# A change to a kernel

A Trainium2 kernel in Tile for eight cores. Each change is traced through the code before it is run; then its result is given, and at the end why.

## The inputs

From the reference program:

~~~python
D_MODEL = 2048
BATCH = 1
SEQ = 256
DEPTH = 2
CHUNK = 64
Q_BLOCK = 128
SB_HEADS = 6
SB_HEAD_DIM = 128
SB_WIDTH = SB_HEADS * SB_HEAD_DIM
SSM_WIDTH = D_MODEL // 4
SSM_GROUP = 16
SSM_GROUPS = SSM_WIDTH // SSM_GROUP
SSM_STATE = 64
DSA_HEADS = 6
DSA_HEAD_DIM = 128
DSA_WIDTH = DSA_HEADS * DSA_HEAD_DIM
IDX_HEADS = 16
IDX_DIM = 64
DSA_MAX_TOPK = 256
REL_BUCKETS = 32
REL_MAX_DIST = 128
D_MIX = SB_WIDTH + SSM_WIDTH + DSA_WIDTH
D_FF = 5504
CONV_WIDTH = 3
N_MOD = 6
LN_EPS = 1e-5
DEEPNORM_ALPHA = (2 * DEPTH) ** 0.25
DEEPNORM_BETA = (8 * DEPTH) ** -0.25
IN_SIZES = (SB_WIDTH, SB_WIDTH, SB_WIDTH, SSM_WIDTH, DSA_WIDTH, DSA_WIDTH, DSA_WIDTH,
            IDX_HEADS * IDX_DIM, IDX_DIM, IDX_HEADS)
IN_COLS = sum(IN_SIZES)
IN_SPLIT_POINTS = tuple(int(s) for s in np.cumsum(IN_SIZES)[:-1])
kernel_name = "hybrid_sb_s5_dsa_deepnorm_adaln_trunk"
~~~

The reference program's inputs, by name, type and shape, before any split over the cores:

~~~text
x: bfloat16 [1, 256, 2048]
c: bfloat16 [1, 2048]
w_ada: bfloat16 [2, 2048, 12288]
b_ada: bfloat16 [2, 12288]
w_in: bfloat16 [2, 2048, 6224]
w_out: bfloat16 [2, 2048, 2048]
ssm_a_re: bfloat16 [2, 32, 64]
ssm_a_im: bfloat16 [2, 32, 64]
ssm_log_dt: bfloat16 [2, 32]
ssm_b_re: bfloat16 [2, 32, 64, 16]
ssm_b_im: bfloat16 [2, 32, 64, 16]
ssm_c_re: bfloat16 [2, 32, 16, 64]
ssm_c_im: bfloat16 [2, 32, 16, 64]
ssm_d: bfloat16 [2, 32, 16]
w_glu: bfloat16 [2, 512, 512]
b_glu: bfloat16 [2, 512]
rel_bias: bfloat16 [32, 6]
ln1_g: bfloat16 [2, 2048]
ln1_b: bfloat16 [2, 2048]
w_up: bfloat16 [2, 2048, 11008]
conv_w: bfloat16 [2, 3, 11008]
conv_b: bfloat16 [2, 11008]
w_down: bfloat16 [2, 5504, 2048]
ln2_g: bfloat16 [2, 2048]
ln2_b: bfloat16 [2, 2048]
~~~

## The kernel

This version passes the check below. Parts that the changes do not touch are left out, as marked.

~~~python
import math
from itertools import islice
import ml_dtypes
import numpy as np
import concourse.bass as bass
from concourse import mybir
BF = mybir.dt.bfloat16
F32 = mybir.dt.float32
AF = mybir.ActivationFunctionType
OP = mybir.AluOpType
AX = mybir.AxisListType
SYNC = mybir.DependencyInfo(mybir.DependencyClass.Sync, mybir.DependencyReason.DATA)
P = 128
T = 256
D = 2048
KT = 16
NFF = 688
NEG = -1e30
ALPHA = 4.0 ** 0.25
SC = 128 ** -0.5
EPS = 1e-5
MAGIC = 12582912.0
CORE = ("core_a", "core_b", "hbm")
GROUPS = [list(range(8))]
Q_OFF = dict(sbq=0, sbk=768, sbv=1536, ssm=2304, dq=2816, dk=3584, dv=4352, iq=5120, ik=6144, iw=6208)
# ... lines 26 to 39 left out
def _bucket(rel):
    n = abs(rel)
    b = n if n < 8 else 8 + sum(n >= x for x in (12, 16, 23, 32, 46, 64, 91))
    return b + (16 if rel > 0 else 0)
def _consts():
# ... lines 45 to 56 left out
    tau = np.tile(np.arange(T, dtype=np.float32)[None], (P, 1))
# ... lines 58 to 69 left out
    own = np.zeros((8, P, P), np.float32)
    pc = np.zeros((8, P, 513), np.float32)
# ... lines 72 to 80 left out
def kernel(tc, ins, outs):
    nc = tc.nc
    pe, dve, act, pool, sp = nc.tensor, nc.vector, nc.scalar, nc.gpsimd, nc.sync
    pid = nc.partition_id()
# ... lines 85 to 87 left out
    own_d = nc.inline_tensor(own_np, "cst_own")
    pc_d = nc.inline_tensor(pc_np, "cst_pc")
    def within(v, hi):
        return nc.s_assert_within(v, 0, hi, skip_runtime_bounds_check_because="the core index is in range(8)")
    head = within(pid - (pid >= 6) - (pid >= 7) * (pid - 6), 5)
    isx = pid >= 6
    bias_scr = nc.dram_tensor("bias_scr", [P, 511], BF)
    def coll(out, in_, stream, **pat):
        with tc.collective(replica_groups=GROUPS, shared_outs=[out], sems=1, stream=stream) as cc:
            inc = cc.remote_dma_broadcast_einops(out, in_, remote_sem=cc.sems[0], **pat)
            cc.wait_inc(cc.sems[0], inc, acquire=[out])
    with (
        tc.sbuf_pool(name="cst", bufs=1) as cst,
        tc.sbuf_pool(name="wts", bufs=1) as wp,
        tc.sbuf_pool(name="work", bufs=1) as wk,
        tc.psum_pool(name="ps", bufs=1) as psp,
        nc.allow_non_contiguous_dma(reason="small parameter loads"),
    ):
        def psum(shape=(P, 512), dtype=F32, tag="mm", name="psmm"):
            return psp.tile(list(shape), dtype, tag=tag, bufs=4 if tag == "mm" else 2, name=name)
        def ptr(shape, dtype=BF):
            return psp.tile(list(shape), dtype, tag="tr", bufs=2, name="pstr")
        def tt(o, a, b, op, eng=dve):
            eng.tensor_tensor(o, a, b, op)
        c16 = cst.tile([16, 128], BF, name="c16")
        sp.dma_start(out=c16[:], in_=ins["c"][0].rearrange("(k p) -> k p", p=128))
        rbc = cst.tile([32, 1], BF, name="rbc")
        pool.dma_start(out=rbc[:], in_=ins["rel_bias"][:, bass.ds(head, 1)])
        pc = cst.tile([P, 513], F32, name="pc")
        own = cst.tile([P, P], BF, name="own")
        cb = cst.tile([P, 1280], BF, name="cb")
        act.dma_start(out=cb[:], in_=cb_d[:, :])
        barow = cst.tile([12, 256], BF, name="barow")
        act.dma_start(out=barow[:], in_=ins["b_ada"][:, :].rearrange("l (m f) -> (l m) f", m=6)[:, bass.ds(pid * 256, 256)])
        ident, negu, negones = cb[:, 0:128], cb[:, 128:256], cb[:, 256:384]
        sbneg, onehot = cb[:, 384:768], cb[0:32, 768:1279]
        NB = 12
        chain = []
        def wdma(out, in_):
            i = sp.dma_start(out=out, in_=in_)
            if len(chain) >= 4:
                tc.add_manual_dep(i.ins, chain[-4].ins.name, SYNC, reason="bounded weight prefetch")
            chain.append(i)
        def cols(dst, src, off, n):
            parts = 4 if n >= 256 else 2
            kk = KT // parts
            for h in range(parts):
                wdma(dst[:, h * kk:(h + 1) * kk, :], src[h * kk * P:(h + 1) * kk * P, bass.ds(off, n)].rearrange("(k p) f -> p k f", p=P))
        def ld_ada(t, l, m):
            cols(t[:, :, 0:256], ins["w_ada"][l], pid * 256 + m * D, 256)
        def ld_win0(t, l):
            cols(t[:, :, 0:64], ins["w_in"][l], pid * 64 + Q_OFF["ssm"], 64)
            cols(t[:, :, 64:128], ins["w_in"][l], Q_OFF["ik"], 64)
        def ld_winq(t, l, half):
            for j, nm in enumerate((("dq", "dk"), ("sbq", "sbk"))[half]):
                base = Q_OFF[nm]
                off = pid * 128 + base + isx * (Q_OFF["iq"] + 128 * (2 * half + j) - base - 768) + (pid >= 7) * 384
                cols(t[:, :, 128 * j:128 * j + 128], ins["w_in"][l], within(off, 6208 - 128), 128)
        def ld_winv(t, l):
            cols(t[:, :, 0:128], ins["w_in"][l], head * 128 + Q_OFF["sbv"], 128)
            cols(t[:, :, 128:256], ins["w_in"][l], head * 128 + Q_OFF["dv"], 128)
            cols(t[:, :, 256:272], ins["w_in"][l], Q_OFF["iw"], 16)
        def ld_wout(t, l, i):
            f = t[:].rearrange("p k f -> p (k f)")
            if i == 0:
                wdma(out=f[:, 0:D], in_=ins["w_out"][l, bass.ds(head * 128, 128), :])
                wdma(out=f[:, D:2 * D], in_=ins["w_out"][l, bass.ds(head * 128 + 1280, 128), :])
            else:
                wdma(out=f[0:64, 0:D], in_=ins["w_out"][l, bass.ds(pid * 64 + 768, 64), :])
        def ld_wup(t, l, i):
            src = ins["w_up"][l]
            if i < 4:
                cols(t[:, :, 0:256], src, pid * NFF + (i // 2) * 256 + (i % 2) * 5504, 256)
            elif i == 4:
                cols(t[:, :, 0:128], src, pid * NFF + 512, 128)
                cols(t[:, :, 128:256], src, pid * NFF + 512 + 5504, 128)
            else:
                cols(t[:, :, 0:48], src, pid * NFF + 640, 48)
                cols(t[:, :, 48:112], src, pid * NFF + 6128, 64)
        def ld_wdn(t, l, i):
            f = t[:].rearrange("p k f -> p (k f)")
            src = ins["w_down"][l]
            for j in range(2):
                k = 2 * i + j
                n = P if k < 5 else 48
                wdma(out=f[0:n, j * D:(j + 1) * D], in_=src[k * P:k * P + n, :])
        stream = []
        for l in range(2):
            if l == 0:
                stream += [(("ada", 0, m), ld_ada, (0, m)) for m in (0, 1)]
            stream += [(("win", l, 0), ld_win0, (l,)), (("win", l, 1), ld_winq, (l, 0)), (("win", l, 2), ld_winq, (l, 1)), (("win", l, 3), ld_winv, (l,))]
            stream += [(("ada", l, m), ld_ada, (l, m)) for m in (2, 3, 4, 5)]
            stream += [(("wout", l, i), ld_wout, (l, i)) for i in range(2)]
            if l == 0:
                stream += [(("ada", 1, m), ld_ada, (1, m)) for m in (0, 1)]
            stream += [(("wup", l, i), ld_wup, (l, i)) for i in range(6)]
            stream += [(("wdn", l, i), ld_wdn, (l, i)) for i in range(3)]
        W = {}
        pos = dict(next=0, done=0)
        def fill(limit=99):
            while pos["next"] < min(len(stream), pos["done"] + NB, limit):
                key, fn, args = stream[pos["next"]]
                W[key] = wp.tile([P, KT, 272], BF, tag="w", bufs=NB, name="w_" + "_".join(map(str, key)))
                fn(W[key], *args)
                pos["next"] += 1
        def done(*key):
            assert stream[pos["done"]][0] == key, (stream[pos["done"]][0], key)
            pos["done"] += 1
            fill()
        fill(2)
        xin = [wk.tile([P, D], BF, tag=f"recv{m}", name=f"xin{m}") for m in range(2)]
# ... lines 199 to 201 left out
        cf = cst.tile([P, 572], F32, name="cf")
# ... lines 203 to 205 left out
        a_re = cst.tile([P, 4], BF, name="a_re")
        a_im = cst.tile([P, 4], BF, name="a_im")
        ldt = cst.tile([P, 4], BF, name="ldt")
        pool.dma_start(out=a_re[:], in_=ins["ssm_a_re"].rearrange("l (i g) p -> (g p) (l i)", i=2))
        pool.dma_start(out=a_im[:], in_=ins["ssm_a_im"].rearrange("l (i g) p -> (g p) (l i)", i=2))
        for g in range(2):
            src = ins["ssm_log_dt"]
            pool.dma_start(
                out=ldt[64 * g:64 * g + 64, :],
                in_=src[:, :].rearrange("l (i g) -> g (l i)", g=2)[g:g + 1, :].to_broadcast([64, 4]),
            )
        b_re = cst.tile([P, 4, 16], BF, name="b_re")
        b_im = cst.tile([P, 4, 16], BF, name="b_im")
        pool.dma_start(out=b_re[:], in_=ins["ssm_b_re"].rearrange("l (i g) p h -> (g p) (l i) h", i=2))
        pool.dma_start(out=b_im[:], in_=ins["ssm_b_im"].rearrange("l (i g) p h -> (g p) (l i) h", i=2))
        c_re = cst.tile([64, 2, 64], BF, name="c_re")
        c_im = cst.tile([64, 2, 64], BF, name="c_im")
        pool.dma_start(out=c_re[:], in_=ins["ssm_c_re"].rearrange("l g h p -> (g h) l p"))
        pool.dma_start(out=c_im[:], in_=ins["ssm_c_im"].rearrange("l g h p -> (g h) l p"))
        eps_t = cst.tile([P, 1], F32, name="eps_t")
        dve.memset(eps_t[:], EPS)
        mhalf = cst.tile([P, 1], F32, name="mhalf")
# ... lines 228 to 230 left out
        cond = cst.tile([P, KT], BF, name="cond")
        csg = cst.tile([P, KT], F32, name="csg")
        act.activation(csg[:], condp[:], AF.Tanh, scale=0.5)
        dve.scalar_tensor_tensor(csg[:], csg[:], 1.0, condp[:], OP.add, OP.mult)
        dve.tensor_scalar(cond[:], csg[:], 0.5, None, OP.mult)
        bap = ptr([P, 2, 12])
        for j in range(2):
            pe.transpose(bap[:, j, :], barow[:, j * P:(j + 1) * P], ident[0:12, 0:12])
        ba = cst.tile([P, 2, 12], F32, name="ba")
        dve.tensor_copy(ba[:], bap[:])
        modn = {l: cst.tile([P, 6, KT], F32, name=f"modn{l}") for l in range(2)}
        def ada(l, ms, stream):
            n = len(ms)
            ps = ptr([P, n * 2], F32)
            for i, m in enumerate(ms):
                w = W["ada", l, m]
                for j in range(2):
                    for k in range(KT):
                        pe.matmul(ps[:, 2 * i + j:2 * i + j + 1], lhsT=w[:, k, j * P:(j + 1) * P], rhs=cond[:, k:k + 1],
                                  start=(k == 0), stop=(k == KT - 1))
                done("ada", l, m)
            loc = cst.tile([P, n, 2], F32, name=f"mloc{l}{ms[0]}")
            dve.tensor_tensor(
                loc[:], ps[:].rearrange("p (m j) -> p m j", j=2),
                ba[:, :, l * 6 + ms[0]:l * 6 + ms[0] + n].rearrange("p j m -> p m j"), OP.add)
            allm = cst.tile([P, 8, n * 2], F32, name=f"mall{l}{ms[0]}")
            coll(allm[:], loc[:].rearrange("p m j -> p (m j)"), stream, repeat="R p f -> S p R f")
            for i, m in enumerate(ms):
                last = dve.tensor_scalar(
                    modn[l][:, m, :].rearrange("p (r j) -> p r j", j=2), allm[:, :, 2 * i:2 * i + 2],
                    0.0 if m in (0, 3) else 1.0, None, OP.add)
            return last
        gate0 = ada(0, [0, 1], "ada")
        u0 = [wk.tile([P, KT, P], BF, tag=f"ug{m}", name=f"u0{m}") for m in range(2)]
        xT = [wk.tile([P, KT, P], BF, tag=f"part{m}", name=f"xT{m}") for m in range(2)]
        for m in range(2):
            for k in range(0, KT, 4):
                tp = ptr([P, 4, P])
                for j in range(4):
# ... lines 270 to 274 left out
        for m in range(2):
            for k in range(KT):
                if k % 4 == 3:
                    act.activation(u0[m][:, k, :], xT[m][:, k, :], AF.Identity, scale=modn[0][:, 1, k:k + 1], bias=modn[0][:, 0, k:k + 1])
                else:
                    dve.tensor_scalar(u0[m][:, k, :], xT[m][:, k, :], modn[0][:, 1, k:k + 1], modn[0][:, 0, k:k + 1], OP.mult, OP.add)
        def late(eng, out, in_):
            i = eng.dma_start(out=out, in_=in_)
            tc.add_manual_dep(i.ins, gate0.ins.name, SYNC, reason="small loads behind the first exchange")
        dskb = cst.tile([64, 4], BF, name="dskb")
        late(pool, dskb[:, 0:2], ins["ssm_d"].rearrange("l g h -> (g h) l"))
        late(pool, dskb[:, 2:4], ins["b_glu"].rearrange("l f -> f l"))
        late(pool, pc[:], pc_d[bass.ds(pid, 1), :, :].rearrange("o p f -> (o p) f"))
        flag, adm = pc[:, 0:1], pc[0:16, 1:513].rearrange("p (m t) -> p m t", m=2)
        late(pool, own[:], own_d[bass.ds(pid, 1), :, :].rearrange("o p f -> (o p) f"))
        wglu = cst.tile([64, 2, 8, 64], BF, name="wglu")
        for l in range(2):
            late(pool, wglu[:, l], ins["w_glu"][l].rearrange("(r p) f -> p r f", p=64))
        lnrow = cst.tile([P, P], BF, name="lnrow")
        for t, nm in enumerate(("ln1_g", "ln1_b", "ln2_g", "ln2_b")):
            late(pool, lnrow[t * 32:(t + 1) * 32, :], ins[nm][:, :].rearrange("l (k p) -> (l k) p", p=P))
        cwT = []
        for l in range(2):
            cw = wk.tile([4, 11 * P], BF, tag=f"recv{l}", name=f"cw{l}")
            dve.memset(cw[:, 1328:1408], 0.0)
            for dst, off, n in ((0, 0, 640), (640, 5504, 640), (1280, 640, 48), (1344, 6144, 48)):
                late(pool, cw[0:3, dst:dst + n], ins["conv_w"][l][:, bass.ds(pid * NFF + off, n)])
                late(pool, cw[3:4, dst:dst + n], ins["conv_b"][l:l + 1, bass.ds(pid * NFF + off, n)])
            cwT.append(cw)
        def ct(name, shape=(P, 4)):
            return cst.tile(list(shape), F32, name=name)
        dt = ct("s_dt")
        act.activation(dt[:], ldt[:], AF.Exp)
        dtar, mag, th = ct("s_dtar"), ct("s_mag"), ct("s_th")
        tt(dtar[:], dt[:], a_re[:], OP.mult)
# ... lines 310 to 312 left out
        cosT = cst.tile([P, 4, T], BF, name="cosT")
        sinT = cst.tile([P, 4, T], BF, name="sinT")
        ab_re, ab_im = ct("s_abre"), ct("s_abim")
        TWO_PI = 6.2831845
        for li in range(4):
            ph = wk.tile([P, T], F32, tag=f"r{li % 2}", name="ph")
            dve.tensor_scalar(ph[:], tau, th[:, li:li + 1], None, OP.mult)
            for dst, one, shift in ((sinT, ab_im, 0.0), (cosT, ab_re, 0.25)):
                src = ph
                if shift:
                    src = wk.tile([P, T], F32, tag=f"sq{li % 2}", name="ph2")
                    dve.tensor_scalar(src[:], ph[:], shift, None, OP.add)
                rn = wk.tile([P, T], F32, tag=f"rl{li % 2}", name="rn")
                dve.tensor_scalar(rn[:], src[:], MAGIC, MAGIC, OP.add, OP.subtract)
                tt(rn[:], src[:], rn[:], OP.subtract)
                act.activation(dst[:, li, :], rn[:], AF.Sin, scale=TWO_PI)
                act.activation(one[:, li:li + 1], rn[:, 1:2], AF.Sin, scale=TWO_PI)
        tt(ab_re[:], ab_re[:], mag[:], OP.mult)
# ... lines 331 to 333 left out
        tt(tmp[:], a_im[:], a_im[:], OP.mult)
        tt(den[:], den[:], tmp[:], OP.add)
        dve.reciprocal(den[:], den[:])
        dve.tensor_scalar(nr[:], ab_re[:], -1.0, None, OP.add)
        tt(f_re[:], nr[:], a_re[:], OP.mult)
        tt(tmp[:], ab_im[:], a_im[:], OP.mult)
        tt(f_re[:], f_re[:], tmp[:], OP.add)
        tt(f_re[:], f_re[:], den[:], OP.mult)
        tt(f_im[:], ab_im[:], a_re[:], OP.mult)
# ... lines 343 to 345 left out
        bb = [cst.tile([P, 4, 16], F32, name=f"bb{r}") for r in range(2)]
        t16 = cst.tile([P, 4, 16], F32, name="t16")
# ... lines 348 to 353 left out
        tt(t16[:], b_re[:], fi_b, OP.mult)
        tt(bb[1][:], bb[1][:], t16[:], OP.add)
        bbT = cst.tile([64, 2, 2, 2, P], BF, name="bbT")
        cT = cst.tile([P, 2, 2, 3, 64], BF, name="cT")
        def ssm_setup(l):
            pb = ptr([64, 4, P])
            for r in range(2):
                bm = wk.tile([P, 2, 4, 16], BF, tag="bm", bufs=2, name="bm")
                for i in range(2):
                    tt(bm[:, i], bb[r][:, 2 * l + i, :].unsqueeze(1).to_broadcast([P, 4, 16]),
                       bmb[:, 4 * i:4 * i + 4].unsqueeze(2).to_broadcast([P, 4, 16]), OP.mult)
                    pe.transpose(pb[:, 2 * r + i, :], bm[:, i].rearrange("p g h -> p (g h)"), ident)
            dve.tensor_copy(bbT[:, l].rearrange("p r i f -> p (r i) f"), pb[:])
            pcx = ptr([P, 4, 64])
            for r, csrc in enumerate((c_re, c_im)):
                cm = wk.tile([64, 4, 64], BF, tag="cm", bufs=2, name="cm")
                tt(cm[:], csrc[:, l, :].unsqueeze(1).to_broadcast([64, 4, 64]),
                   bmc.unsqueeze(2).to_broadcast([64, 4, 64]), OP.mult)
                for i in range(2):
                    pe.transpose(pcx[:, 2 * r + i, :], cm[:, 2 * i:2 * i + 2, :].rearrange("p h f -> p (h f)"), ident[0:64, 0:64])
            dve.tensor_copy(cT[:, l, :, 0, :], pcx[:, 0:2, :])
            dve.tensor_scalar(cT[:, l, :, 1, :], pcx[:, 0:2, :], -1.0, None, OP.mult)
            dve.tensor_scalar(cT[:, l, :, 2, :], pcx[:, 2:4, :], -1.0, None, OP.mult)
        dsk = cst.tile([64, 4], F32, name="dsk")
        dve.tensor_copy(dsk[:, 0:2], dskb[:, 0:2])
        dve.tensor_scalar(dsk[:, 2:4], dskb[:, 2:4], 0.5, None, OP.mult)
        magt = []
        for l in range(2):
            mt = cst.tile([P, 2, P], F32, name=f"magt{l}")
            for i in range(2):
                pool.memset(mt[:, i, 0:1], 0.0)
                pool.tensor_scalar(mt[:, i, 1:P], tau[:, 1:P], 0.0, mag[:, 2 * l + i:2 * l + i + 1], OP.mult, OP.add)
            magt.append(mt)
        rbias = cst.tile([P, 2, T], BF, name="rbias")
        def bias_setup():
            rb32 = cst.tile([32, P], BF, name="rb32")
            dve.tensor_copy(rb32[:], rbc[:].to_broadcast([32, P]))
            bvp = psum()
            pe.matmul(bvp[:, 0:511], lhsT=rb32[:], rhs=onehot, start=True, stop=True)
            bv = wk.tile([P, 512], BF, tag="r0", name="bv")[:, 0:511]
            dve.tensor_copy(bv[:], bvp[:, 0:511])
            pool.dma_start(out=bias_scr[:, :], in_=bv[:])
            for qb in range(2):
                pool.dma_start(out=rbias[:, qb, :], in_=bass.AP(bias_scr, 255 - 128 * qb, [[510, P], [1, T]]))
        def conv_setup(l):
            pt = ptr([P, 11, 4])
            for i in range(11):
                pe.transpose(pt[:, i, :], cwT[l][:, i * P:(i + 1) * P], ident[0:4, 0:4])
            ctile = cst.tile([P, 11, 4], F32, name=f"cwT{l}")
            dve.tensor_copy(ctile[:], pt[:])
            dve.tensor_scalar(ctile[:, 5:10], ctile[:, 5:10], 0.5, None, OP.mult)
            dve.tensor_scalar(ctile[64:112, 10], ctile[64:112, 10], 0.5, None, OP.mult)
            cwT[l] = ctile
        lnT = cst.tile([P, 4, 2, KT], F32, name="lnT")
        def ln_setup():
            lnp = ptr([P, P])
            pe.transpose(lnp[:], lnrow[:], ident)
            dve.tensor_copy(lnT[:].rearrange("p t l k -> p (t l k)"), lnp[:])
        class U0:
            def __init__(self, t):
                self.t = t
            def natural(self, m):
                pass
            def rhs(self, k):
                return self.t[:, k, :]
            lhs = rhs
        class UG:
            def __init__(self, t):
                self.t = t
            def rhs(self, k):
                return self.t[:, :, (k % 2) * 8 + k // 2, :]
            def natural(self, m):
                self.n = wk.tile([P, KT, 8, 16], BF, tag=f"part{m}", name="unat")
                dve.tensor_copy(self.n[:].rearrange("p k r a -> p r k a"), self.t[:])
            def lhs(self, k):
                return self.n[:, (k % 2) * 8 + k // 2].rearrange("p r a -> p (r a)")
        def ln_rows(nm, l):
            t = cst.tile([P, T], BF, name=f"{nm}_{l}r")
            late(pool, t[:], bass.AP(ins[nm], l * D, [[T, 8], [0, 16], [1, T]]))
            return t
        xob = wk.tile([P, 2, T], BF, tag="az", name="xob")
        xv = ins["x"][0].rearrange("(m t) (q f) -> q m t f", m=2, q=8)
        for m in range(2):
            late(pool, xob[:, m, :], xv[:, m, bass.ds(pid * 16, 16), :])
        xa = []
        for m in range(2):
            t = wk.tile([P, T], F32, tag=f"xa{m}", bufs=2, name=f"xa{m}")
            dve.tensor_copy(t[:], xob[:, m, :])
            xa.append(t)
        def gate_rows(l, mod, name):
            g = wk.tile([P, 2, 8, 16], F32, tag="gexp", name="gexp")
            dve.tensor_copy(g[:], modn[l][:, mod, :].rearrange("p (q j) -> p j q", j=2).unsqueeze(3).to_broadcast([P, 2, 8, 16]))
            ps = psum([P, T])
            for j in range(2):
                pe.matmul(ps[:, j * P:(j + 1) * P], lhsT=g[:, j].rearrange("p q t -> p (q t)"), rhs=identf,
                          start=(j == 0), stop=(j == 1), skip_group_check=True)
            t = wk.tile([P, T], F32, tag=name, name=name)
            act.copy(t[:], ps[:])
            return t
        def mod_scale(l, sc_m, sh_m, gsl, bsl, name):
            s = wk.tile([P, KT], F32, tag="ms", bufs=2, name=f"s{name}")
            t = wk.tile([P, KT], F32, tag="mt", bufs=2, name=f"t{name}")
            sv = s[:].rearrange("p (j q) -> p j q", j=2)
            tv = t[:].rearrange("p (j q) -> p j q", j=2)
            nat = lambda ap: ap.rearrange("p (q j) -> p j q", j=2)
            sc, sh = nat(modn[l][:, sc_m, :]), nat(modn[l][:, sh_m, :])
            dve.tensor_tensor(sv, nat(gsl), sc, OP.mult)
            dve.tensor_tensor(tv, nat(bsl), sc, OP.mult)
            dve.tensor_tensor(tv, tv, sh, OP.add)
            return s, t
        mm = lambda o, a, b, st, sp_: pe.matmul(o, lhsT=a, rhs=b, start=st, stop=sp_, skip_group_check=True)
        W2 = lambda key, l, i, c0, n: W[key, l, i // 2][:].rearrange("p k f -> p (k f)")[:, (i % 2) * D + c0:(i % 2) * D + c0 + n]
        def proj(m, lhs_list, w, box):
            part = wk.tile([P, 8, T], BF, tag=f"part{m}", name=f"part{m}")
            n = len(lhs_list)
            pss = [psum() for _ in range(4)]
            for i, (lf, kk) in enumerate(lhs_list):
                if i < n - 2:
                    for q in range(4):
                        pe.matmul(pss[q][:], lhsT=lf, rhs=w(i, q * 512, 512)[0:kk, :], start=(i == 0), stop=False)
                    yield
            for q in range(4):
                for i in (n - 2, n - 1):
                    lf, kk = lhs_list[i]
                    pe.matmul(pss[q][:], lhsT=lf, rhs=w(i, q * 512, 512)[0:kk, :], start=(i == 0), stop=(i == n - 1))
                dst = part[:, 2 * q:2 * q + 2, :].rearrange("p b f -> p (b f)")
                if q % 2:
                    act.copy(dst, pss[q][:])
                else:
                    dve.tensor_copy(dst, pss[q][:])
            yield
            recv = wk.tile([P, 8, T], BF, tag=f"recv{m}", name=f"recv{m}")
            coll(recv[:], part[:], f"rs{m}", rearrange="R (S a) b c -> S (b a) R c")
            box["recv"] = recv
            yield
        def norm(m, box, gate, xa_m, s_t, t_t, grow, brow, last):
            recv = box["recv"]
            r = wk.tile([P, T], F32, tag=f"r{m}", name="r")
            st = wk.tile([P, 2], F32, tag="st", bufs=2, name="st")
            ps = psum([P, T])
            for R in range(8):
                pe.matmul(ps[:], lhsT=ident, rhs=recv[:, R, :], start=(R == 0), stop=(R == 7))
            dve.tensor_tensor(r[:], ps[:], gate[:], OP.mult)
            dve.scalar_tensor_tensor(r[:], xa_m[:], ALPHA, r[:], OP.mult, OP.add, accum_out=st[:, 0:1])
            sq = wk.tile([P, T], F32, tag=f"sq{m}", name="sq")
            act.activation(sq[:], r[:], AF.Square, accum_out=st[:, 1:2])
            yield
            pst = ptr([P, 2], F32)
            pe.matmul(pst[:], lhsT=bo, rhs=st[:], start=True, stop=True)
            sm = wk.tile([P, 4], F32, tag="sm", bufs=2, name="sm")
            dve.tensor_copy(sm[:, 0:2], pst[:])
            dve.scalar_tensor_tensor(sm[:, 2:3], sm[:, 0:1], sm[:, 0:1], sm[:, 1:2], OP.mult, OP.subtract)
            dve.tensor_scalar(sm[:, 3:4], sm[:, 2:3], -1.0, EPS, OP.mult, OP.add)
            pool.tensor_tensor(sm[:, 3:4], sm[:, 3:4], mhalf[:], OP.pow)
            if not last:
                nb = wk.tile([P, T], BF, tag=f"nb{m}", name="nb")
# ... lines 510 to 514 left out
                um = wk.tile([P, KT, 16], F32, tag=f"sq{m}", name="um")
                tt(um[:], tp[:].rearrange("p j (q t) -> p (j q) t", q=8), s_t[:].unsqueeze(2).to_broadcast([P, KT, 16]), OP.mult)
                ub = wk.tile([P, KT, 16], BF, tag=f"ub{m}", name="ub")
                tt(ub[:], um[:], t_t[:].unsqueeze(2).to_broadcast([P, KT, 16]), OP.add)
                ug = wk.tile([P, 8, KT, 16], BF, tag=f"ug{m}", name="ug")
                coll(ug[:].rearrange("p r k t -> p r (k t)"), ub[:].rearrange("p k t -> p (k t)"), f"ag{m}", repeat="R p f -> S p R f")
                box["u"] = UG(ug)
                yield
                nx = wk.tile([P, T], F32, tag=f"xa{m}", bufs=2, name="xa")
                dve.tensor_scalar(nx[:], r[:], sm[:, 0:1], sm[:, 3:4], OP.subtract, OP.mult)
                tt(nx[:], nx[:], grow[:], OP.mult)
                tt(nx[:], nx[:], brow[:], OP.add)
                box["x"] = nx
                yield
                return
            nf = wk.tile([P, T], F32, tag=f"sq{m}", name="nf")
            dve.tensor_scalar(nf[:], r[:], sm[:, 0:1], sm[:, 3:4], OP.subtract, OP.mult)
            tt(nf[:], nf[:], grow[:], OP.mult)
            yo = wk.tile([P, T], BF, tag=f"nb{m}", name="yo")
            tt(yo[:], nf[:], brow[:], OP.add)
            fin = wk.tile([P, 8, T], BF, tag=f"ug{m}", name="fin")
            coll(fin[:], yo[:], f"ag{m}", repeat="R p f -> S p R f")
            ov = outs[0][0].rearrange("(m r a) (q f) -> m q a r f", m=2, r=8, q=8)
            for q in range(8):
                (sp, act)[q % 2].dma_start(out=ov[m, q], in_=fin[q * 16:q * 16 + 16])
        allrows = [{nm: ln_rows(nm, l) for nm in ("ln1_g", "ln1_b", "ln2_g", "ln2_b")} for l in range(2)]
        hf = lambda m: slice(m * P, (m + 1) * P)
        def step(g, n=1):
            for _ in range(n):
                next(g, None)
        def fin(*gs):
            gs = list(gs)
            while gs:
                for g in list(gs):
                    try:
                        next(g)
                    except StopIteration:
                        gs.remove(g)
        order = tc.manual_schedule(engines={mybir.EngineType.PE})
        order.__enter__()
        U = [U0(u0[0]), U0(u0[1])]
        prev = None
        for l in range(2):
            rows = allrows[l]
            us = wk.tile([64, T], BF, name="us")
            kx = wk.tile([P, T], BF, name="kx")
            tb = wk.tile([P, 4, T], BF, name="tb")
            vn = wk.tile([P, 2, 256], BF, name="vn")
            iw = wk.tile([P, 2, 16], BF, name="iw")
            sbo = wk.tile([P, T], BF, name="sbo")
            dso = wk.tile([P, T], BF, name="dso")
            so = wk.tile([64, T], BF, name="so")
            carry = []
            st8 = [dict(), dict()]
            def qblocks(m):
                pb = psum([P, 4, P])
                for b in range(4):
                    for k in range(KT):
                        pe.matmul(pb[:, b, :], lhsT=W["win", l, 1 + b // 2][:, k, P * (b % 2):P * (b % 2) + P], rhs=U[m].rhs(k),
                                  start=(k == 0), stop=(k == KT - 1))
                    if b < 3:
                        yield
                qs = wk.tile([P, 8, 4, 16], BF, tag="qs", bufs=2, name="qs")
                dve.tensor_copy(qs[:, :, 0:2], pb[:, 0:2].rearrange("p b (s a) -> p s b a", a=16))
                act.copy(qs[:, :, 2:4], pb[:, 2:4].rearrange("p b (s a) -> p s b a", a=16))
                qr = wk.tile([P, 8, 64], BF, tag="qr", bufs=2, name="qr")
# ... lines 581 to 585 left out
            def keys(m):
                p5 = psum([P, P])
                for k in range(KT):
                    pe.matmul(p5[:], lhsT=W["win", l, 0][:, k, 0:128], rhs=U[m].rhs(k), start=(k == 0), stop=(k == KT - 1))
                act.copy(us[:, hf(m)], p5[0:64, :])
                act.copy(kx[64:128, hf(m)], p5[64:128, :])
                dve.tensor_copy(kx[0:64, hf(m)], p5[64:128, :])
                yield
            def values(m):
                U[m].natural(m)
                pv = psum([P, 272])
                for k in range(KT):
                    pe.matmul(pv[:], lhsT=U[m].lhs(k), rhs=W["win", l, 3][:, k, :], start=(k == 0), stop=(k == KT - 1))
                act.copy(iw[:, m, :], pv[:, 256:272])
                act.copy(vn[:, m, :], pv[:, 0:256])
                yield
            def scores(m):
                n = P * (m + 1)
                pw = ptr([P, 16], F32)
                pe.matmul(pw[:], lhsT=own[:], rhs=iw[:, m, :], start=True, stop=True)
                wm = wk.tile([P, 2, 16], F32, tag="wm", bufs=2, name="wm")
                tt(wm[:], hmask, pw[:].unsqueeze(1).to_broadcast([P, 2, 16]), OP.mult)
                wsel = wk.tile([P, 2], F32, tag="wsel", bufs=2, name="wsel")
                dve.reduce_sum(wsel[:], wm[:], AX.X)
                selw = wk.tile([P, 2, 16], F32, tag="selw", bufs=2, name="selw")
# ... lines 611 to 613 left out
                for par in range(2):
# ... lines 615 to 618 left out
                    t = wk.tile([P, n], F32, tag=f"rl{par}", name="rl")
# ... lines 620 to 628 left out
                work = wk.tile([16, n], F32, tag="work", name="work")
                tt(work[:], sc_ps[:], adm[:, m, 0:n], OP.add)
                yield
                for _ in range(8):
                    m8 = wk.tile([16, 8], F32, tag="m8", bufs=2, name="m8")
# ... lines 634 to 636 left out
                nm = wk.tile([16, n], BF, tag="nm", name="nm")
                dve.tensor_scalar(nm[:], work[:], -2.5e38, NEG, OP.is_gt, OP.mult)
                nmask = wk.tile([P, n], BF, tag=f"nmask{m}", name="nmask")
# ... lines 640 to 642 left out
            def ssm(m):
# ... lines 644 to 647 left out
                bu = wk.tile([P, 2, 2, P], BF, tag="bu", name="bu")
# ... lines 649 to 651 left out
                st_ = lambda nm: wk.tile([P, 2, P], BF, tag=nm, name=nm)
# ... lines 653 to 659 left out
                g = [wk.tile([P, 2, P], BF, tag=f"sg{r}", bufs=2, name="sg") for r in range(2)]
                for r, x in enumerate((x1, x3)):
                    if m:
                        c = wk.tile([P, 2], F32, tag="sc", bufs=2, name="sc")
# ... lines 664 to 679 left out
                ys = wk.tile([64, P], F32, tag="ys", name="ys")
                dve.scalar_tensor_tensor(ys[:], us[:, hf(m)], dsk[:, l:l + 1], yp[:], OP.mult, OP.add)
                y2 = wk.tile([64, P], F32, tag="y2", name="y2")
# ... lines 683 to 689 left out
                yg = wk.tile([64, P], BF, tag="yg", bufs=2, name="yg")
                tt(yg[:], y2[:], ys[:], OP.mult)
                yall = wk.tile([64, 8, P], BF, tag="yall", bufs=2, name="yall")
# ... lines 693 to 697 left out
                sg = wk.tile([64, P], F32, tag="y2", name="sgl")
# ... lines 699 to 702 left out
            def stick(m):
# ... lines 704 to 709 left out
                az = wk.tile([P, n], F32, tag="az", name="az")
# ... lines 711 to 713 left out
                spl = wk.tile([P, n], BF, tag="spl", name="spl")
# ... lines 715 to 719 left out
                wt = wk.tile([P, n], BF, tag="wt", name="wt")
# ... lines 721 to 727 left out
            def sparse(m):
# ... lines 729 to 734 left out
                sx = wk.tile([P, 4], F32, tag="sx", bufs=2, name="sx")
                dve.reduce_max(sx[:, 0:1], lg[:], AX.X, negate=True)
                pn = wk.tile([P, n], BF, tag="pn", name="pn")
                act.activation(pn[:], lg[:], AF.Exp, bias=sx[:, 0:1], accum_out=sx[:, 1:2])
                dve.reciprocal(sx[:, 2:3], sx[:, 1:2])
                dve.tensor_scalar(pn[:], pn[:], sx[:, 2:3], flag, OP.mult, OP.mult)
                yield
                pT = ptr([P, n])
                for kb in range(m + 1):
                    pe.transpose(pT[:, hf(kb)], pn[:, hf(kb)], ident)
                pts = wk.tile([P, n], BF, tag="pts", name="pts")
# ... lines 746 to 751 left out
                yield
            def outp(m, box):
                lst = [(sbo[:, hf(m)], P), (so[:, hf(m)], 64), (dso[:, hf(m)], P)]
                return proj(m, lst, lambda i, c0, n: W2("wout", l, (0, 2, 1)[i], c0, n), box)
            hT = wk.tile([P, 6, T], BF, tag="hT", name="hT")
            tails = wk.tile([P, 11, 2], F32, tag="tails", name="tails")
            dve.memset(tails[:], 0.0)
            def up(m, UF):
                def conv(key, col, i, np_):
                    ps = psum([P, P + 2])
                    for k in range(KT):
                        pe.matmul(ps[0:np_, 2:P + 2], lhsT=W["wup", l, key][:, k, col:col + np_], rhs=UF.rhs(k), start=(k == 0), stop=(k == KT - 1))
                    dve.tensor_copy(ps[0:np_, 0:2], tails[0:np_, i, :])
                    dst = wk.tile([P, P], F32, tag="cv", bufs=4, name="cv")
                    w = lambda j: cwT[l][0:np_, i, j:j + 1]
                    act.activation(dst[0:np_, :], ps[0:np_, 2:P + 2], AF.Identity, scale=w(2), bias=w(3))
                    dve.scalar_tensor_tensor(dst[0:np_, :], ps[0:np_, 1:P + 1], w(1), dst[0:np_, :], OP.mult, OP.add)
                    dve.scalar_tensor_tensor(dst[0:np_, :], ps[0:np_, 0:P], w(0), dst[0:np_, :], OP.mult, OP.add)
                    if m == 0:
                        act.copy(tails[0:np_, i, :], ps[0:np_, P:P + 2])
                    return dst
                for i in (5, 0, 1, 2, 3, 4):
                    np_ = P if i < 5 else 48
# ... lines 775 to 779 left out
                    else:
                        cg = conv(5, 0, 10, 112)
                        cv = wk.tile([P, P], F32, tag="cv", bufs=4, name="cvl")
                        dve.tensor_copy(cv[0:48, :], cg[64:112, :])
                    sg = wk.tile([P, P], F32, tag="sgf", bufs=2, name="sgf")
                    act.activation(sg[0:np_, :], cg[0:np_, :], AF.Tanh, scale=0.5)
                    dve.scalar_tensor_tensor(sg[0:np_, :], sg[0:np_, :], 1.0, cg[0:np_, :], OP.add, OP.mult)
                    tt(hT[0:np_, i, hf(m)], sg[0:np_, :], cv[0:np_, :], OP.mult)
                    yield
            def down(m, box):
                ks = (5, 0, 1, 2, 3, 4)
                lst = [(hT[0:(P if i < 5 else 48), i, hf(m)], P if i < 5 else 48) for i in ks]
                return proj(m, lst, lambda i, c0, n: W2("wdn", l, ks[i], c0, n), box)
            q = [qblocks(m) for m in range(2)]
            ix = [scores(m) for m in range(2)]
            sm_ = [ssm(m) for m in range(2)]
            sb = [stick(m) for m in range(2)]
            ds = [sparse(m) for m in range(2)]
            if l == 0:
                for b in range(2):
# ... lines 800 to 812 left out
                fin(ix[0], islice(sm_[0], 3))
                step(ix[1], 2)
                step(sb[0], 2)
                step(sm_[1], 4)
                ln_setup()
                conv_setup(0)
                conv_setup(1)
                ssm_setup(1)
            else:
                step(q[0], 2)
                step(prev)
                step(q[0])
                step(prev)
# ... lines 826 to 828 left out
                U[1] = box2[1]["u"]
                xa[1] = box2[1]["x"]
                fin(values(0))
                step(sm_[0], 4)
# ... lines 833 to 843 left out
            for i in range(4):
                done("win", l, i)
            if l == 1:
                ada(l, [2, 3, 4, 5], "ada")
            fin(islice(ix[1], 2), islice(sm_[1], 3))
            step(sb[1])
            fin(islice(ix[1], 1), sm_[0])
            fin(islice(ix[1], 3), ds[0])
            box1 = [dict(act=True), {}]
            box2 = [{}, {}]
# ... lines 854 to 856 left out
            if l == 0:
                ada(l, [2, 3, 4, 5], "ada")
            gate_m = gate_rows(l, 2, "gate_m")
            gate_f = gate_rows(l, 5, "gate_f")
            s1, t1 = mod_scale(l, 4, 3, lnT[:, 0, l, :], lnT[:, 1, l, :], "f")
            ln1 = [norm(m, box1[m], gate_m, xa[m], s1, t1, rows["ln1_g"], rows["ln1_b"], False) for m in range(2)]
            fin(ln1[0])
            fin(sm_[1])
            fin(ds[1])
            fin(outp(1, box1[1]))
            done("wout", l, 0)
            done("wout", l, 1)
            u0_ = up(0, box1[0]["u"])
            step(u0_, 2)
# ... lines 871 to 873 left out
            step(u0_, 1)
            fin(ln1[1])
            fin(u0_)
            xa = [box1[0]["x"], box1[1]["x"]]
            fin(down(0, box2[0]))
            if l == 0:
                ada(1, [0, 1], "ada")
                s2, t2 = mod_scale(1, 1, 0, lnT[:, 2, 0, :], lnT[:, 3, 0, :], "m")
            else:
                s2 = t2 = None
            ln2 = [norm(m, box2[m], gate_f, xa[m], s2, t2, rows["ln2_g"], rows["ln2_b"], l == 1) for m in range(2)]
            u1_ = up(1, box1[1]["u"])
            step(u1_, 2)
# ... lines 887 to 892 left out
            for i in range(6):
                done("wup", l, i)
            fin(down(1, box2[1]))
            for i in range(3):
                done("wdn", l, i)
            if l == 0:
                U = [box2[0]["u"], None]
                xa = [box2[0]["x"], None]
                prev = ln2[1]
            else:
# ... lines 903 to 905 left out
~~~

## The check

Each version is built for the chip and then run in the instruction-level simulator with its race detector on. The run must end, and the outputs must be finite and agree with the reference within bounds. A version can fail by a data race, a semaphore race, a deadlock, NaN or inf, wrong values, a read of memory that it has not written, or a refusal by the build. The simulator fills memory that was never written with NaN and refuses most reads of bytes that still belong to an earlier tile. Tile gives a tile its slot at its first write; tiles of one tag take their slots in the order in which the code first writes them, while other ready work may be reordered; a deadlock over slots is found when the kernel is built. The race detector takes semaphore waits and drains, with what follows from them, as order. Queue order serves between TensorE's matmuls and transposes, except in the row-tile case below; on another engine it does not order a compute instruction's write after an earlier compute instruction's read, whatever the distance. It also counts as data races, when nothing orders them, two engines on one PSUM bank and 32-partition quadrant, reads included; two matmuls from different row tiles of one tiling mode into one bank and quadrant; and two Pool instructions in which different Q7 cores both read or both write the same 16 partitions, the cores being counted from each operand's start partition. A wait on an engine's compute instruction covers its earlier compute instructions. Most reads of SBUF or PSUM bytes last written under another tensor's name are refused, padding included.

## Change 1, to the kernel above

~~~diff
--- before.py
+++ after.py
@@ -171,6 +171,39 @@
                 k = 2 * i + j
                 n = P if k < 5 else 48
                 wdma(out=f[0:n, j * D:(j + 1) * D], in_=src[k * P:k * P + n, :])
+        dskb = cst.tile([64, 4], BF, name="dskb")
+        wglu = cst.tile([64, 2, 8, 64], BF, name="wglu")
+        flag, adm = pc[:, 0:1], pc[0:16, 1:513].rearrange("p (m t) -> p m t", m=2)
+        lnrow = cst.tile([P, P], BF, name="lnrow")
+        xob = wk.tile([P, 2, T], BF, tag="az", name="xob")
+        cwT = [None, None]
+        allrows = [{}, {}]
+        def ld_mix():
+            sp.dma_start(out=own[:], in_=own_d[bass.ds(pid, 1), :, :].rearrange("o p f -> (o p) f"))
+            sp.dma_start(out=pc[:], in_=pc_d[bass.ds(pid, 1), :, :].rearrange("o p f -> (o p) f"))
+            sp.dma_start(out=dskb[:, 0:2], in_=ins["ssm_d"].rearrange("l g h -> (g h) l"))
+            sp.dma_start(out=dskb[:, 2:4], in_=ins["b_glu"].rearrange("l f -> f l"))
+            for l in range(2):
+                sp.dma_start(out=wglu[:, l], in_=ins["w_glu"][l].rearrange("(r p) f -> p r f", p=64))
+        def ld_ln(l):
+            if l == 0:
+                for t, nm in enumerate(("ln1_g", "ln1_b", "ln2_g", "ln2_b")):
+                    sp.dma_start(out=lnrow[t * 32:(t + 1) * 32, :], in_=ins[nm][:, :].rearrange("l (k p) -> (l k) p", p=P))
+                xv = ins["x"][0].rearrange("(m t) (q f) -> q m t f", m=2, q=8)
+                for m in range(2):
+                    sp.dma_start(out=xob[:, m, :], in_=xv[:, m, bass.ds(pid * 16, 16), :])
+            for nm in ("ln1_g", "ln1_b", "ln2_g", "ln2_b"):
+                t = cst.tile([P, T], BF, name=f"{nm}_{l}r")
+                sp.dma_start(out=t[:], in_=bass.AP(ins[nm], l * D, [[T, 8], [0, 16], [1, T]]))
+                allrows[l][nm] = t
+        def ld_conv(l):
+            cw = wk.tile([4, 11 * P], BF, tag="cwrow", name=f"cw{l}")
+            pool.memset(cw[:, 1328:1408], 0.0)
+            for dst, off, n in ((0, 0, 640), (640, 5504, 640), (1280, 640, 48), (1344, 6144, 48)):
+                sp.dma_start(out=cw[0:3, dst:dst + n], in_=ins["conv_w"][l][:, bass.ds(pid * NFF + off, n)])
+                sp.dma_start(out=cw[3:4, dst:dst + n], in_=ins["conv_b"][l:l + 1, bass.ds(pid * NFF + off, n)])
+            cwT[l] = cw
+        hooks = {("win", 0, 3): (ld_mix,), ("wout", 0, 1): (lambda: ld_ln(0), lambda: ld_conv(0)), ("wup", 0, 5): (lambda: ld_ln(1),)}
         stream = []
         for l in range(2):
             if l == 0:
@@ -189,6 +222,8 @@
                 key, fn, args = stream[pos["next"]]
                 W[key] = wp.tile([P, KT, 272], BF, tag="w", bufs=NB, name="w_" + "_".join(map(str, key)))
                 fn(W[key], *args)
+                for h in hooks.get(key, ()):
+                    h()
                 pos["next"] += 1
         def done(*key):
             assert stream[pos["done"]][0] == key, (stream[pos["done"]][0], key)
@@ -256,11 +291,10 @@
             allm = cst.tile([P, 8, n * 2], F32, name=f"mall{l}{ms[0]}")
             coll(allm[:], loc[:].rearrange("p m j -> p (m j)"), stream, repeat="R p f -> S p R f")
             for i, m in enumerate(ms):
-                last = dve.tensor_scalar(
+                dve.tensor_scalar(
                     modn[l][:, m, :].rearrange("p (r j) -> p r j", j=2), allm[:, :, 2 * i:2 * i + 2],
                     0.0 if m in (0, 3) else 1.0, None, OP.add)
-            return last
-        gate0 = ada(0, [0, 1], "ada")
+        ada(0, [0, 1], "ada")
         u0 = [wk.tile([P, KT, P], BF, tag=f"ug{m}", name=f"u0{m}") for m in range(2)]
         xT = [wk.tile([P, KT, P], BF, tag=f"part{m}", name=f"xT{m}") for m in range(2)]
         for m in range(2):
@@ -278,29 +312,6 @@
                     act.activation(u0[m][:, k, :], xT[m][:, k, :], AF.Identity, scale=modn[0][:, 1, k:k + 1], bias=modn[0][:, 0, k:k + 1])
                 else:
                     dve.tensor_scalar(u0[m][:, k, :], xT[m][:, k, :], modn[0][:, 1, k:k + 1], modn[0][:, 0, k:k + 1], OP.mult, OP.add)
-        def late(eng, out, in_):
-            i = eng.dma_start(out=out, in_=in_)
-            tc.add_manual_dep(i.ins, gate0.ins.name, SYNC, reason="small loads behind the first exchange")
-        dskb = cst.tile([64, 4], BF, name="dskb")
-        late(pool, dskb[:, 0:2], ins["ssm_d"].rearrange("l g h -> (g h) l"))
-        late(pool, dskb[:, 2:4], ins["b_glu"].rearrange("l f -> f l"))
-        late(pool, pc[:], pc_d[bass.ds(pid, 1), :, :].rearrange("o p f -> (o p) f"))
-        flag, adm = pc[:, 0:1], pc[0:16, 1:513].rearrange("p (m t) -> p m t", m=2)
-        late(pool, own[:], own_d[bass.ds(pid, 1), :, :].rearrange("o p f -> (o p) f"))
-        wglu = cst.tile([64, 2, 8, 64], BF, name="wglu")
-        for l in range(2):
-            late(pool, wglu[:, l], ins["w_glu"][l].rearrange("(r p) f -> p r f", p=64))
-        lnrow = cst.tile([P, P], BF, name="lnrow")
-        for t, nm in enumerate(("ln1_g", "ln1_b", "ln2_g", "ln2_b")):
-            late(pool, lnrow[t * 32:(t + 1) * 32, :], ins[nm][:, :].rearrange("l (k p) -> (l k) p", p=P))
-        cwT = []
-        for l in range(2):
-            cw = wk.tile([4, 11 * P], BF, tag=f"recv{l}", name=f"cw{l}")
-            dve.memset(cw[:, 1328:1408], 0.0)
-            for dst, off, n in ((0, 0, 640), (640, 5504, 640), (1280, 640, 48), (1344, 6144, 48)):
-                late(pool, cw[0:3, dst:dst + n], ins["conv_w"][l][:, bass.ds(pid * NFF + off, n)])
-                late(pool, cw[3:4, dst:dst + n], ins["conv_b"][l:l + 1, bass.ds(pid * NFF + off, n)])
-            cwT.append(cw)
         def ct(name, shape=(P, 4)):
             return cst.tile(list(shape), F32, name=name)
         dt = ct("s_dt")
@@ -427,19 +438,6 @@
                 dve.tensor_copy(self.n[:].rearrange("p k r a -> p r k a"), self.t[:])
             def lhs(self, k):
                 return self.n[:, (k % 2) * 8 + k // 2].rearrange("p r a -> p (r a)")
-        def ln_rows(nm, l):
-            t = cst.tile([P, T], BF, name=f"{nm}_{l}r")
-            late(pool, t[:], bass.AP(ins[nm], l * D, [[T, 8], [0, 16], [1, T]]))
-            return t
-        xob = wk.tile([P, 2, T], BF, tag="az", name="xob")
-        xv = ins["x"][0].rearrange("(m t) (q f) -> q m t f", m=2, q=8)
-        for m in range(2):
-            late(pool, xob[:, m, :], xv[:, m, bass.ds(pid * 16, 16), :])
-        xa = []
-        for m in range(2):
-            t = wk.tile([P, T], F32, tag=f"xa{m}", bufs=2, name=f"xa{m}")
-            dve.tensor_copy(t[:], xob[:, m, :])
-            xa.append(t)
         def gate_rows(l, mod, name):
             g = wk.tile([P, 2, 8, 16], F32, tag="gexp", name="gexp")
             dve.tensor_copy(g[:], modn[l][:, mod, :].rearrange("p (q j) -> p j q", j=2).unsqueeze(3).to_broadcast([P, 2, 8, 16]))
@@ -494,7 +492,7 @@
             for R in range(8):
                 pe.matmul(ps[:], lhsT=ident, rhs=recv[:, R, :], start=(R == 0), stop=(R == 7))
             dve.tensor_tensor(r[:], ps[:], gate[:], OP.mult)
-            dve.scalar_tensor_tensor(r[:], xa_m[:], ALPHA, r[:], OP.mult, OP.add, accum_out=st[:, 0:1])
+            dve.scalar_tensor_tensor(r[:], xa_m, ALPHA, r[:], OP.mult, OP.add, accum_out=st[:, 0:1])
             sq = wk.tile([P, T], F32, tag=f"sq{m}", name="sq")
             act.activation(sq[:], r[:], AF.Square, accum_out=st[:, 1:2])
             yield
@@ -524,7 +522,7 @@
                 dve.tensor_scalar(nx[:], r[:], sm[:, 0:1], sm[:, 3:4], OP.subtract, OP.mult)
                 tt(nx[:], nx[:], grow[:], OP.mult)
                 tt(nx[:], nx[:], brow[:], OP.add)
-                box["x"] = nx
+                box["x"] = nx[:]
                 yield
                 return
             nf = wk.tile([P, T], F32, tag=f"sq{m}", name="nf")
@@ -537,7 +535,7 @@
             ov = outs[0][0].rearrange("(m r a) (q f) -> m q a r f", m=2, r=8, q=8)
             for q in range(8):
                 (sp, act)[q % 2].dma_start(out=ov[m, q], in_=fin[q * 16:q * 16 + 16])
-        allrows = [{nm: ln_rows(nm, l) for nm in ("ln1_g", "ln1_b", "ln2_g", "ln2_b")} for l in range(2)]
+        xa = [xob[:, m, :] for m in range(2)]
         hf = lambda m: slice(m * P, (m + 1) * P)
         def step(g, n=1):
             for _ in range(n):
@@ -816,7 +814,7 @@
                 step(sm_[1], 4)
                 ln_setup()
                 conv_setup(0)
-                conv_setup(1)
+                ld_conv(1)
                 ssm_setup(1)
             else:
                 step(q[0], 2)
@@ -877,6 +875,7 @@
             xa = [box1[0]["x"], box1[1]["x"]]
             fin(down(0, box2[0]))
             if l == 0:
+                conv_setup(1)
                 ada(1, [0, 1], "ada")
                 s2, t2 = mod_scale(1, 1, 0, lnT[:, 2, 0, :], lnT[:, 3, 0, :], "m")
             else:
~~~

### Trace

1. Hunks in order.
 - Loader hunk: creates dskb, wglu, lnrow (pool cst), xob (pool wk, tag "az"), the flag/adm views, and the lists cwT and allrows. It defines ld_mix, ld_ln and ld_conv on the sp queue, with cw under a new tag "cwrow", and the table hooks.
 - fill hunk: calls the hooks after a weight load.
 - ada hunk: no instruction returned, gate0 gone.
 - late hunk: `late` and its loads removed, with their waits on gate0.
 - x hunk: ln_rows, the old xob and the F32 copies into tags "xa0"/"xa1" removed.
 - norm hunks: the operand is `xa_m` instead of `xa_m[:]`, and box["x"] = nx[:].
 - xa hunk: `xa = [xob[:, m, :] for m in range(2)]`.
 - Setup hunks: conv_setup(1) moves to after down(0) of layer 0, and ld_conv(1) takes its old place.

2. Do the hooks run, and in time? The stream indices are ada(0,0), ada(0,1) = 0, 1; win = 2..5; ada 2..5 = 6..9; wout = 10, 11; ada(1,0..1) = 12, 13; wup = 14..19. `fill(2)` issues 0 and 1. No later than the first `done("ada", 0, 0)`, the limit is 1 + 12 = 13, so indices up to 12 are issued. That covers ("win",0,3) and ("wout",0,1), so ld_mix, ld_ln(0) and ld_conv(0) are traced before any layer-0 mixing code. ("wup",0,5), index 19, needs done ≥ 8, which the layer-0 win and ada completions give (2 + 4 + 4 = 10). `rows = allrows[l]` holds a reference to a dict that is filled before layer 1. Names and order close.

3. Are the sp loads legal? The Trainium skill's DMA page lets only GpSimd-issued DMAs cast. dskb, wglu, lnrow, xob, the rows and cw are bf16; their sources are parameters, and other bf16 parameters already load through sp and act (c, b_ada, weights). pc is F32, as pc starts in _consts. own is a bf16 tile, and the dtype in which own_np leaves _consts is in left-out lines, so nothing is concluded about a cast there.

4. Is cw ordered and fully written? Columns 0..1327 come from the 640, 640 and 48 wide loads. The memset covers 1328..1407, then 1344..1391 is overwritten by the last load. Tile tracks that overlap between pool and the DMA. All 11*128 = 1408 columns are written on 4 partitions. Tag "cwrow" has one slot. cw0 is last read by the transposes in conv_setup(0), which comes before `ld_conv(1)` in the code. cw1 is therefore able to take the slot, and conv_setup(1) reads it later, before up() of layer 1. No cycle there. The new tag costs 2816 bytes per partition; the total cannot be formed from the printed lines.

5. Is the mixed operand legal? `dve.scalar_tensor_tensor(r[:], xa_m, ALPHA, r[:], ...)` now reads bf16 SBUF with an F32 r. The vector engine computes in fp32 and converts streams, and the old code merely widened the same bf16 values, so the value is unchanged. In later norms xa_m is nx[:], an AP. `xa[1] = box2[1]["x"]` also gets an AP. The operand forms agree.

6. How long does xob live? In the old code, xob was read by two `dve.tensor_copy(t[:], xob[:, m, :])` right after its load. Its last reader depended only on that load, so its slot was released early and the residual lived in tags "xa0"/"xa1". In the new code those copies are gone. xa[0] and xa[1] are views of xob itself, and their reader is norm's `scalar_tensor_tensor(r[:], xa_m, ...)`, reached through `ln1 = [norm(m, box1[m], gate_m, xa[m], ...)]` in layer 0.

7. Who else uses tag "az"? stick has `az = wk.tile([P, n], F32, tag="az", name="az")`, with n up to 256, hence 1024 bytes; xob is 2*256*2 = 1024 bytes. Pool wk has bufs=1 and neither call overrides it, so the tag has one slot. First writes by code order: xob at the ("wout",0,1) hook, then az of stick(0) in layer 0, then az of stick(1). The az writing lines are among 711 to 713, left out, but the tile is made for stick's work.

8. Could the az write go before xob, or beside it? No: one slot, and first writes of a tag follow code order. az of stick(0) must wait for xob's release, which depends on every accessor of xob, both norm reads included.

9. What do those norm reads need? For m = 0, `dve.tensor_tensor(r[:], ps[:], gate[:], OP.mult)` writes r before the read of xob. ps sums `recv = box["recv"]`, which comes from proj in outp. outp(m) takes `(sbo[:, hf(m)], P)` as its first operand. sbo is the stick branch's output tile, and the chain from az to spl, wt and sbo lies partly in left-out lines.
 For m = 1, `fin(outp(1, box1[1]))` similarly needs sbo[:, hf(1)], and ln1[1] runs after it.

10. The cycle by hand, first trip: az(0) write waits for release of xob; release waits for norm(0) and norm(1) of layer 0; norm(0) waits for recv0; recv0 waits for part0; part0 waits for matmuls on sbo[:, 0:128]; sbo waits for stick(0), which uses az(0). Closed. Trip for m = 1 closes again through az(1). Is there a second slot or another early release? bufs=1 on wk and no `bufs` on either tile call, so neither exists. PE is under a manual schedule, so its stream cannot step past stick's matmuls either. Even if sbo(0) somehow bypassed az, the norm(1) read traced much later would still hold xob through stick(1).

11. Remaining places. Removing gate0 leaves only ordinary dependencies: the loads now sit in the sp stream and Tile supplies their waits before ln_setup, conv_setup and the readers of flag, adm and own. The xin/recv tags lose the cw tiles, which removes sharing rather than adding any. The ln rows are fresh cst tiles, each wholly written by one broadcast DMA, whose source may repeat. None of these fails on what is printed.

12. Weighing. The own cast is undetermined and rests on an unseen line. The one certain fault is that xob keeps the only "az" slot until the layer-0 norms, which need the stick results that need that slot. It arises on every schedule and no reordering helps. The forecast is a slot deadlock, to be found when the kernel is built.

Verdict before the run: it deadlocks (chance of passing: 3 in 100).

### Result

The version deadlocked.

~~~text
concourse.bass_interp.DeadlockException: Deadlock detected!
Tile tails_2351 (needed by I-2352, InstMemset from kernel.py::756) is waiting for a slot of tag 'tails' (without tag= or offset=, a tile's tag is its name) of pool 'work' (bufs=1); all of that tag's slots are held by tails_548.
Tile cw1_1027 (needed by I-1028, InstMemset from kernel.py::201) is waiting for a slot of tag 'cwrow' of pool 'work' (bufs=1); all of that tag's slots are held by cw0_208.
Tile az_868 (needed by I-869, InstActivation from kernel.py::709) is waiting for a slot of tag 'az' (without tag= or offset=, a tile's tag is its name) of pool 'work' (bufs=1); all of that tag's slots are held by xob_126.
If the tiles on a line above must be live at the same time, raise bufs= for their tag or give some of them another tag.
Core 0, ins I-870, InstActivation from kernel.py::710 deadlocked waiting for instruction I-869, InstActivation from kernel.py::709 to complete in instruction I-870
Core 0, ins I-871, InstActivation from kernel.py::711 deadlocked waiting for instruction I-870, InstActivation from kernel.py::710 to complete in instruction I-871
Core 0, ins I-873, InstTensorScalarPtr from kernel.py::713 deadlocked waiting for instruction I-871, InstActivation from kernel.py::711 to complete in instruction I-873
Core 0, ins I-873, InstTensorScalarPtr from kernel.py::713 deadlocked waiting for instruction I-869, InstActivation from kernel.py::709 to complete in instruction I-873
Core 0, ins I-961, InstMatmult from kernel.py::462 deadlocked waiting for instruction I-873, InstTensorScalarPtr from kernel.py::713 to complete in instruction I-961
Core 0, ins I-963, InstActivation from kernel.py::719 deadlocked waiting for instruction I-961, InstMatmult from kernel.py::462 to complete in instruction I-963
Core 0, ins I-965, InstMatmult from kernel.py::462 deadlocked waiting for instruction I-963, InstActivation from kernel.py::719 to complete in instruction I-965
[cut]
~~~

## Trying a fix

Steps 6 to 10 already found this: az_868 waits for the one "az" slot, held by xob_126. Waiting on cw0_208 and tails_548 likely follows from the halted PE order. xob needs a slot outlasting both layer-0 ln1 norms; "xa0" has two, equally large, already paid for.

~~~diff
--- before.py
+++ after.py
@@ -176,5 +176,5 @@
         flag, adm = pc[:, 0:1], pc[0:16, 1:513].rearrange("p (m t) -> p m t", m=2)
         lnrow = cst.tile([P, P], BF, name="lnrow")
-        xob = wk.tile([P, 2, T], BF, tag="az", name="xob")
+        xob = wk.tile([P, 2, T], BF, tag="xa0", bufs=2, name="xob")
         cwT = [None, None]
         allrows = [{}, {}]
~~~

xob takes 1024 bytes, as nx does, so the work pool gains nothing. In "xa0", ln1[0] writes the second slot; ln2[0] of layer 0 needs xob's slot only after fin(ln1[1]) has read it. Nothing then holds "az" before stick. The mixed operand has a printed precedent with us in ys. Remaining risk: the sp loads or cw1's single "cwrow" slot hide another fault, which appears unlikely. Chance of passing: 87 in 100.

The patched version passed the check.

The run confirms that the moved tile removes the deadlock and, in the simulator only since no chip ran it, that no further fault lay behind it. The sync-queue loads, the bf16 residual and the single "cwrow" slot passed along with it. The patch cures the fault and gives up no part of the change. If the third "xa0" tile takes the slot of `xob`, it waits for both layer-0 ln1 reads of `xob`, which the code already places before it. No other printed place needs the same mend.

## Why change 1 failed

The deciding rule comes from Tile's slot model and is shown in the message: a tile keeps its slot until its last access, and a later tile of that tag waits for it when all of the tag's slots are held. Before the change, `xob` shared "az" too, but `dve.tensor_copy(t[:], xob[:, m, :])` moved the residual into "xa0" and "xa1", so the slot came free without waiting for any norm.

On a chip. The build stops while the instructions are being ordered, so no program exists and nothing reaches a chip.

The trace in hindsight. The forecast was right. Steps 6, 7 and 10 decided it: the longer life of `xob`, the shared single slot, the closed loop.

Step 9 rested on left-out lines for the chain from `az` to `sbo`; the message confirms its start, from I-869 through I-873 to I-961. Step 3 left open the load of `own` on the sync queue; the patched version keeps that load, so it builds and agrees in the simulator. The bf16 residual of step 5 is kept as well. Step 4 found no cycle of its own over "cwrow"; the message lists that slot as waiting, and the patched version passes with the slot and conv_setup(1) untouched, so that wait was a consequence. So was the wait over "tails", whose lines the patch does not touch either.

To carry over. When a change replaces an early copy out of a tile by later reads of the tile itself, list the other tiles of its tag and check that none of its new readers depends on one of them getting the same slot.
